# A change to a kernel

A Trainium2 kernel in raw Bass. Each change is traced through the code before it is run; then its result is given, and at the end why.

## The inputs

From the reference program:

~~~python
D_MODEL = 1024
BATCH = 1
SEQ = 1024
DEPTH = 1
D_MIX = D_MODEL
A_GROUPS = 8
A_GROUP_DIM = 64
A_WIDTH = A_GROUPS * A_GROUP_DIM
A_CONV = 3
DN_HEADS = 4
DN_HEAD_DIM = 128
DN_WIDTH = DN_HEADS * DN_HEAD_DIM
DN_CONV = 4
CHUNK = 64
D_FF = 2816
FF_CONV = 3
P_IN = 3 * A_WIDTH + 4 * DN_WIDTH + 2 * DN_HEADS
N_MOD = 6
EPS = 1e-6
kernel_name = "hybrid_shortconv_gdn_convffn_adaln"
_drawn_inputs = setup_inputs
def setup_inputs(seed: int = 0) -> dict:
    key = jax.random.key(seed)
    ks = jax.random.split(key, 20)
    f32 = jnp.float32
    def nrm(k, shape, s):
        return jax.random.normal(k, shape, f32) * s
    def gain(k, shape):
        return 1.0 + 0.02 * jax.random.normal(k, shape, f32)
    dt = jnp.exp(jax.random.uniform(ks[10], (DEPTH, DN_HEADS), f32, math.log(1e-3), math.log(1e-1)))
    return {
        'x': nrm(ks[0], (BATCH, SEQ, D_MODEL), 1.0),
        'c': nrm(ks[1], (BATCH, D_MODEL), 1.0),
        'ada_w': nrm(ks[2], (DEPTH, D_MODEL, N_MOD * D_MODEL), 0.5 * D_MODEL ** -0.5),
        'ada_b': nrm(ks[3], (DEPTH, N_MOD * D_MODEL), 0.02),
        'norm1_w': gain(ks[4], (DEPTH, D_MODEL)),
        'w_in': nrm(ks[5], (DEPTH, D_MODEL, P_IN), D_MODEL ** -0.5),
        'conv_a_w': nrm(ks[6], (DEPTH, A_CONV, A_WIDTH), A_CONV ** -0.5),
        'norm_a_w': gain(ks[7], (DEPTH, A_WIDTH)),
        'conv_qkv_w': nrm(ks[8], (DEPTH, DN_CONV, 3 * DN_WIDTH), DN_CONV ** -0.5),
        'a_log': jnp.log(jax.random.uniform(ks[9], (DEPTH, DN_HEADS), f32, 1.0, 16.0)),
        'dt_bias': dt + jnp.log(-jnp.expm1(-dt)),
        'norm_dn_w': gain(ks[11], (DEPTH, DN_HEAD_DIM)),
        'w_out': nrm(ks[12], (DEPTH, D_MIX, D_MODEL), D_MIX ** -0.5),
        'norm2_w': gain(ks[13], (DEPTH, D_MODEL)),
        'w_up': nrm(ks[14], (DEPTH, D_MODEL, 2 * D_FF), D_MODEL ** -0.5),
        'conv_ff_w': nrm(ks[15], (DEPTH, FF_CONV, 2 * D_FF), FF_CONV ** -0.5),
        'w_down': nrm(ks[16], (DEPTH, D_FF, D_MODEL), D_FF ** -0.5),
        'norm_f_w': gain(ks[17], (D_MODEL,)),
    }
def setup_inputs(seed=0):
    import zlib
    import numpy as np
    out = dict(_drawn_inputs(seed))
    spreads = {}
    factors = {'norm1_w': 6.676,
     'norm_a_w': 8.0,
     'a_log': 3.026,
     'norm_dn_w': 8.0,
     'norm2_w': 8.0,
     'norm_f_w': 2.887}
    for name, (base, spread) in spreads.items():
        noise = np.random.default_rng([zlib.crc32(name.encode()), seed]).standard_normal(out[name].shape)
        drawn = base * np.exp(spread * noise) if base else spread * noise
        out[name] = __import__('jax').numpy.asarray(drawn.astype(out[name].dtype))
    for name, factor in factors.items():
        out[name] = (out[name] * factor).astype(out[name].dtype)
    return out
~~~

## The kernel

This version passes the check below. Parts that the changes do not touch are left out, as marked.

~~~python
import math
from contextlib import ExitStack
import concourse.bass as bass
from concourse import mybir
F32 = mybir.dt.float32
F32R = mybir.dt.float32r
ALU = mybir.AluOpType
ACT = mybir.ActivationFunctionType
AX_X = mybir.AxisListType.X
P = 128
KIB = 1024
BANK = 512
def ds(start, n):
    return bass.ds(start, n)
def build_program(nc, x, c, ada_w, ada_b, norm1_w, w_in, conv_a_w, norm_a_w, conv_qkv_w, a_log,
# ... lines 16 to 20 left out
    NH = a_log.shape[1]
    KT = D // P
    TT = L // P
# ... lines 24 to 27 left out
    GROUP = 64
    LEVELS = 7
    SUB = 16
    NB = P // SUB
    assert (L, D, AT, NH, DNW) == (1024, 1024, 4, 4, NH * P) and FT % 2 == 0
    ctx = ExitStack()
    with ctx:
        base = 16512 + 64
# ... lines 36 to 49 left out
        def small(name, shape, dt=F32):
            n = 4 * math.prod(shape)
            t = sb(name, cursor[0], shape, dt)
            cursor[0] += (n + 31) // 32 * 32
            assert cursor[0] <= 229344, cursor
            return t
        ident = small("ident", [P])
        ones = small("ones", [P])
        causal = small("causal", [P])
# ... lines 59 to 61 left out
        B_LEVELS = list(range(int(math.log2(SUB)), LEVELS))
        LB = len(B_LEVELS)
# ... lines 64 to 81 left out
        ba = small("ba", [TT, 2 * NH])
        w_ba = small("w_ba", [KT, 2 * NH])
        gate_rows = small("gate_rows", [2, NH])
        g = small("g", [TT, NH])
        beta = small("beta", [TT, NH])
        neg_beta = small("neg_beta", [TT, NH])
        tmp_g = sb("tmp_g", o_w + 52 * KIB + 4 * LEVELS * P, [TT, NH])
        tmp_m = sb("tmp_m", o_w + 52 * KIB + 4 * LEVELS * P + 128, [TT, NH])
        gate_by_head = sb("gate_by_head", cursor[0] - 4 * (TT * NH * 3 + 2 * NH + KT * 2 * NH + TT * 2 * NH),
# ... lines 91 to 97 stand in the diff
        rows_b = sb("rows_b", o_w + 24 * KIB + 512, [P])
        rows_c = sb("rows_c", o_w + 24 * KIB + 1024, [P])
# ... lines 100 to 114 left out
        ada_sum = small("ada_sum", [6, P])
        p1 = sb("p1", o_sum, [BANK])
        def dn(name, n, slots=None):
            shape = [NH, P] if slots is None else [slots, NH, P]
            return sb(name, o_w + 2 * n * KIB, shape)
# ... lines 120 to 126 stand in the diff
        um = dn("um", 9, 2)
        um_done = dn("um_done", 11)
        kg = dn("kg", 12, 2)
        qd = dn("qd", 14, 2)
        att = dn("att", 16, 2)
        kd = dn("kd", 18, 2)
        rr = dn("rr", 20)
        vn = dn("vn", 21)
        st = dn("st", 22)
# ... lines 136 to 139 left out
        lower_lanes = sb("lower_lanes", o_w + 30 * KIB, [2, SUB, SUB])
# ... lines 141 to 185 left out
        grid_dram = nc.dram_tensor("grid_dram", [2, NH * TT, P], F32).ap()
# ... lines 187 to 189 left out
        def bank(n, count=1, width=None):
            v = ps[:, n:n + count, :].rearrange("p b n -> p (b n)")
            return v if width is None else v.rearrange("p (q n) -> p q n", n=width)
        def sem(name):
            return ctx.enter_context(nc.semaphore(name))
        def sems(name, count):
            return [sem(f"{name}{n}") for n in range(count)]
        class s:
# ... lines 198 to 212 left out
            tile_mm = sem("tile_mm")
            wo_raw_in = sem("wo_raw_in")
            dn_kc = sem("dn_kc")
# ... lines 216 to 251 left out
            dn_egb = sem("dn_egb")
            dn_kg = sem("dn_kg")
            dn_o = sem("dn_o")
            dn_qd = sem("dn_qd")
# ... lines 256 to 279 left out
            k_norm = sem("k_norm")
# ... lines 281 to 283 left out
            q_norm = sem("q_norm")
            z_taken = sems("z_taken", 2)
# ... lines 286 to 292 stand in the diff
            dn_kdec = sem("dn_kdec")
            dn_o_copied = sem("dn_o_copied")
            dn_t1 = sem("dn_t1")
            dn_t1_copied = sem("dn_t1_copied")
# ... lines 297 to 302 left out
            diag_moved = sem("diag_moved")
            lane_step = sem("lane_step")
# ... lines 305 to 323 left out
            gate_step = sem("gate_step")
# ... lines 325 to 365 left out
        AX, AC, AB, K, Q, V, Z = range(7)
# ... lines 367 to 382 left out
        def nth(pos, j):
            return j * NPOS + pos + 1
        def slot_free(pos, j):
            before = [p for p in range(pos) if W_SLOT[p] == W_SLOT[pos]]
            if before:
# ... lines 388 to 394 stand in the diff
        L_DONE = L_LOWER + 2 * (SUB - 1)
        (M_GRID, M_GATES) = (16, 32)
# ... lines 397 to 401 left out
        def wait_reuse(engine, sem, value):
            if not (isinstance(value, int) and value <= 0):
                engine.wait_ge(sem, value)
# ... lines 405 to 468 left out
        SUM_STEPS = 6
# ... lines 470 to 475 left out
        def _(sp):
# ... lines 477 to 501 left out
            sp.dma_start(gate_rows[:, 0, :], a_log.to_broadcast([P, NH])).then_inc(s.gate_rows_in, 16)
            sp.dma_start(gate_rows[:, 1, :], dt_bias.to_broadcast([P, NH])).then_inc(s.gate_rows_in, 16)
# ... lines 504 to 507 left out
            def load_w(pos, j):
# ... lines 509 to 512 left out
                else:
                    wait(s.w_lo_done, slot_free(pos, j))
                sp.dma_start(w_raw[:, slot, :, :],
                             columns).then_inc(raw_in(slot), 16)
            def load_ada(b, j):
                first = GT1 * P + (j * 8 + b) * P
                if b < 2:
                    wait(s.ada_mm, j)
                else:
                    wait(s.ada_summed, j * 8 + b - 1)
# ... lines 523 to 531 stand in the diff
                    load_w(AX, j + 1)
            load_w(AX, 0)
            sp.wait_ge(s.norm_lo, LO2)
            sp.wait_ge(s.norm_lo_odd, UNITS // 2)
            sp.wait_ge(s.ba_mm, UNITS)
# ... lines 537 to 547 stand in the diff
                sp.dma_start(kk_dram[hd, :, 0:P * P].rearrange("n (r c) -> r n c", c=P),
                             kk_rows[hd][:, :, :]).then_inc(s.diag_moved, 16)
            sp.wait_ge(s.diag_moved, M_KK_OUT)
            sp.wait_ge(s.w_lo_done, NH * NPOS)
            for m in range(2):
                blocks = kk_dram[2 * m:2 * m + 2, :, :].rearrange("h n (b e) -> (h n b) e", e=SUB * P + SUB)
                sp.dma_start(kk_lanes[:, m, :, :],
                             blocks[:, 0:SUB * P].rearrange("l (r c) -> l r c", c=P)[:, :, 0:SUB]
                             ).then_inc(s.diag_moved, 16)
            sp.wait_ge(s.lane_step, L_DONE)
            sp.dma_start(inv_dram.rearrange("(m h) n b r c -> (h n b) m (r c)", m=2),
                         inv_lanes[:, :, :, :].rearrange("p m r c -> p m (r c)")).then_inc(s.diag_moved, 16)
# ... lines 560 to 565 stand in the diff
                sp.dma_start(inv_rows[:, hd, 1:TT, :], inv_v[:, hd, 1:TT, :]).then_inc(s.diag_moved, 16)
            sp.wait_ge(s.mod_taken, NH)
            for n, column in enumerate((GT1, GT2)):
                sp.dma_start(gate_dram[n].rearrange("(k p) -> p k", p=P), mod[:, column:column + KT],
                             allow_slow_non_contiguous=True).then_inc(s.rows_moved, 16)
            sp.wait_ge(s.tile_mm, NH * NPOS)
            for k in range(KT):
                sp.dma_start(wo_raw_of(k), wout_v[:, k, :].rearrange("p (a n) -> p a n", n=BANK)
                             ).then_inc(s.wo_raw_in, 16)
            sp.wait_ge(s.ada_mm, NH)
# ... lines 576 to 581 stand in the diff
            sp.wait_ge(s.out_mm, 2 * TT)
            def load_up(f):
                raw, arrived = w_up_raw[f % 2], s.up_raw_in[f % 2]
# ... lines 585 to 639 left out
        def _(pool):
# ... lines 641 to 646 left out
            built(pool.affine_select(out=ident[:, :], in_=ident[:, :], compare_op=ALU.not_equal, fill=1.0,
                                     base=0, pattern=[[-1, P]], channel_multiplier=1))
# ... lines 649 to 652 left out
            built(pool.affine_select(out=causal[:, :], in_=ones[:, :], compare_op=ALU.is_ge, fill=0.0,
                                     base=0, pattern=[[1, P]], channel_multiplier=-1))
            gv = group_ones[:, :].rearrange("p (a n) -> p a n", n=GROUP)
            ov = ones[:, :].rearrange("p (a n) -> p a n", n=GROUP)
            built(pool.affine_select(out=gv, in_=ov, compare_op=ALU.is_ge, fill=0.0,
                                     base=0, pattern=[[-GROUP, P // GROUP], [0, GROUP]], channel_multiplier=1))
            built(pool.affine_select(out=gv, in_=gv, compare_op=ALU.is_ge, fill=0.0,
                                     base=GROUP - 1, pattern=[[GROUP, P // GROUP], [0, GROUP]],
                                     channel_multiplier=-1))
# ... lines 662 to 676 left out
            for n, width in enumerate((4, 2, 1)):
                pool.wait_ge(s.ada_first_step, n + 1)
                pool.tensor_tensor(a[:, 0:width, :], a[:, 0:width, :], a[:, width:2 * width, :],
                                   ALU.add).then_inc(s.ada_first_step, 1)
# ... lines 681 to 683 left out
            def ada_block(b, j):
                a, done = ada_raw[:, b % 2, :, :], (j * 8 + b) * 3
                pool.wait_ge(s.ada_in[b % 2], 16 * (4 * j + b // 2 + 1))
                pool.tensor_tensor(a, a, c_act[:, :].unsqueeze(2).to_broadcast([P, KT, P]),
                                   ALU.mult).then_inc(s.ada_step, 1)
                pool.wait_ge(s.ada_step, done + 1)
                pool.tensor_tensor(a[:, 0:4, :], a[:, 0:4, :], a[:, 4:8, :], ALU.add).then_inc(s.ada_step, 1)
                pool.wait_ge(s.ada_step, done + 2)
                pool.tensor_tensor(a[:, 0:2, :], a[:, 0:2, :], a[:, 2:4, :], ALU.add).then_inc(s.ada_step, 1)
                pool.wait_ge(s.ada_step, done + 3)
# ... lines 694 to 702 stand in the diff
                    proj_lo(AX, j + 1)
# ... lines 704 to 713 stand in the diff
                pool.tensor_tensor(kg[:, slot, :, :], kc[:, :, :], egb[:, :, :], ALU.mult).then_inc(s.dn_kg, 1)
                wait_reuse(pool, s.dn_o, n - 1)
                pool.wait_ge(s.q_norm, NH)
                pool.tensor_tensor(qd[:, slot, :, :], q_t[:, :, ds(n * P, P)], egb[:, :, :],
                                   ALU.mult).then_inc(s.dn_qd, 1)
            def ya_lo(k):
                pool.wait_ge(s.ya_hi, k + 1)
                pool.tensor_tensor(h[:, :, 1, ds(k, 1), :].rearrange("p t a n -> p (a t) n"),
                                   a_t[:, ds(k, 1), :].rearrange("p a (t n) -> p (a t) n", n=P),
                                   h[:, :, 0, ds(k, 1), :].bitcast(F32).rearrange("p t a n -> p (a t) n"),
                                   ALU.subtract).then_inc(s.ya_lo, 1)
# ... lines 725 to 727 left out
            def yb_lo(hd):
                pool.wait_ge(s.yb_hi, hd + 1)
                pool.tensor_tensor(h[:, :, 1, AT + hd, :], q_t[:, hd, :].rearrange("p (t n) -> p t n", n=P),
                                   h[:, :, 0, AT + hd, :].bitcast(F32), ALU.subtract).then_inc(s.yb_lo, 1)
# ... lines 732 to 734 left out
            for index, lev in enumerate(B_LEVELS):
# ... lines 736 to 739 left out
                built(pool.affine_select(out=m, in_=m, compare_op=ALU.is_ge, fill=0.0, base=-b,
                                         pattern=[[-2 * b, nb], [0, b]], channel_multiplier=1))
                built(pool.affine_select(out=m, in_=m, compare_op=ALU.is_ge, fill=0.0, base=2 * b - 1,
                                         pattern=[[2 * b, nb], [0, b]], channel_multiplier=-1))
            m = level_mask[:, LB, :].rearrange("p (b n) -> p b n", n=SUB)
            built(pool.memset(m, 1.0))
            built(pool.affine_select(out=m, in_=m, compare_op=ALU.is_ge, fill=0.0, base=0,
                                     pattern=[[-SUB, NB], [0, SUB]], channel_multiplier=1))
            built(pool.affine_select(out=m, in_=m, compare_op=ALU.is_ge, fill=0.0, base=SUB - 1,
                                     pattern=[[SUB, NB], [0, SUB]], channel_multiplier=-1))
# ... lines 750 to 844 left out
        def _(act):
# ... lines 846 to 871 left out
            for u in range(UNITS):
                wait(s.norm_hf, u + 1)
                act.activation(unit(h, 0, u), hf_unit(u), ACT.Copy).then_inc(s.norm_hi, 1)
            wait(s.gates_in, 1)
            act.activation(tmp_g[:, :, :], tmp_g[:, :, :], ACT.Exp).then_inc(s.gate_act, 1)
            act.activation(beta[:, :, :], ba[:, :, 0:NH], ACT.Exp, scale=-1.0).then_inc(s.gate_act, 1)
            wait(s.gate_rows_in, 32)
            act.activation(gate_rows[:, 0, :], gate_rows[:, 0, :], ACT.Exp).then_inc(s.gate_act, 1)
            wait(s.gate_act, 1)
            act.activation(tmp_g[:, :, :], tmp_g[:, :, :], ACT.Ln, bias=one_col[:, 0:1]).then_inc(s.gate_act, 1)
            def tap(dst, src, weights, col, done):
                act.activation(dst, src, ACT.Copy, scale=weights[:, ds(col, 1)]).then_inc(done, 1)
            def inverse_norm(n, scale, bias):
# ... lines 885 to 887 left out
                if bias is None:
                    act.activation(sq[:, :], sq[:, :], ACT.Exp, scale=-0.5).then_inc(s.stat_rs, 1)
                else:
# ... lines 891 to 896 stand in the diff
                proj_hi(AC, j, j * NPOS)
                wait(s.tile_mm, j * NPOS + 1)
                act.activation(flat(a_t, j), bank(T_BANK[AX], 2), ACT.Copy).then_inc(s.ax_taken, 1)
# ... lines 900 to 902 left out
                proj_hi(K, j)
# ... lines 904 to 907 left out
                wait(s.tile_mm, j * NPOS + 4)
# ... lines 909 to 916 left out
                wait(s.tile_mm, j * NPOS + 5)
                tap(flat(q_t, j), bank(T_BANK[Q], 2), col_b, C_QKV + 3 * 3 * NH + j, s.conv_tapped)
                proj_hi(Z, j)
                wait(s.conv_step, 11 * j + 8)
                act.activation(flat(q_t, j), flat(q_t, j), ACT.Silu).then_inc(s.silu_done, 1)
                wait(s.tile_mm, j * NPOS + 6)
                tap(flat(v_t, j), bank(T_BANK[V], 2), col_b, C_QKV + 3 * 3 * NH + 2 * NH + j, s.conv_tapped)
                inverse_norm(3 * j + 1, 1.0, None)
# ... lines 925 to 930 stand in the diff
                                       bank(KK_BANK[index], 2), ACT.Copy).then_inc(s.kk_copied, 1)
# ... lines 932 to 940 stand in the diff
                for half in range(2):
                    act.activation(flat(z_t, j)[:, half * BANK:(half + 1) * BANK], bank(T_BANK[Z] + half),
# ... lines 943 to 947 left out
            def dn_vc(n):
                wait_reuse(act, s.dn_r, n)
# ... lines 950 to 975 stand in the diff
                if c:
                    act.wait_ge(s.dn_o, n - 1)
                    act.activation(q_t[:, :, ds((n - 2) * P, P)], bank(7, 1, P), ACT.Copy).then_inc(s.dn_o_copied, 1)
                if b:
                    act.wait_ge(s.dn_b, (n - 1) * B_STEPS + 3 * (LB - 1))
                    wait_reuse(act, s.dn_v, n - 1)
                    act.activation(um_done[:, :, 0:P // 2], um[:, 1 - slot, :, 0:P // 2],
                                   ACT.Copy).then_inc(s.dn_um_copied, 1)
            def ya_hi(k):
                act.activation(h[:, :, 0, ds(k, 1), :].rearrange("p t a n -> p (a t) n"),
                               a_t[:, ds(k, 1), :].rearrange("p a (t n) -> p (a t) n", n=P),
                               ACT.Copy).then_inc(s.ya_hi, 1)
            def wo_hi(k):
                wait(s.wo_gated, k + 1)
                act.activation(wo_part(k)[:, 0, :].rearrange("p (a n) -> p a n", n=BANK), wo_raw_of(k),
                               ACT.Copy).then_inc(s.wo_hi, 1)
            wait(s.tile_mm, NH * NPOS)
# ... lines 993 to 1210 left out
        def _(dve):
# ... lines 1212 to 1301 left out
            def conv_tap(dst, src, weight, lag, done):
                dve.scalar_tensor_tensor(out=dst[:, lag:L], in0=src[:, 0:L - lag], scalar=weight,
                                         in1=dst[:, lag:L], op0=ALU.mult, op1=ALU.add).then_inc(done, 1)
            def conv4(j, dst, src, kind):
# ... lines 1306 to 1311 left out
                conv_tap(dst, src, col_b[:, ds(col + 3 * NH, 1)], 2, s.conv_step)
                dve.wait_ge(s.conv_step, steps + 2)
                conv_tap(dst, src, col_b[:, ds(col, 1)], 3, s.conv_step)
            def squares_lo(store, j, n):
                dve.wait_ge(*((s.ya_raw, j + 1), (s.silu_done, 3 * j + 1), (s.silu_done, 3 * j + 2))[n])
                dve.wait_ge(*((s.q_norm, j), (s.ya_norm, j + 1), (s.k_norm, j + 1))[n])
                dve.tensor_tensor(sq[:, :], flat(store, j), flat(store, j), ALU.mult).then_inc(s.sq_raw, 1)
                dve.wait_ge(s.sq_raw, 3 * j + n + 1)
# ... lines 1320 to 1325 stand in the diff
                gates = gate_lanes[:, 0, :, :]
                dve.tensor_tensor(lower_lanes[:, :, :, :], gates.unsqueeze(2).to_broadcast([P, 2, SUB, SUB]),
                                  gates.unsqueeze(3).to_broadcast([P, 2, SUB, SUB]),
                                  ALU.subtract).then_inc(s.lane_step, 1)
            def lane_beta():
                dve.wait_ge(s.lane_step, L_EXP)
                dve.tensor_tensor(lower_lanes[:, :, :, :], lower_lanes[:, :, :, :],
                                  gate_lanes[:, 1, :, :].unsqueeze(3).to_broadcast([P, 2, SUB, SUB]),
                                  ALU.mult).then_inc(s.lane_step, 1)
                dve.wait_ge(s.lane_step, L_SCALED)
                dve.wait_ge(s.tile_mm, NH * NPOS)
                dve.memset(inv_lanes[:, :, :, :], 0.0).then_inc(s.lane_step, 1)
                dve.wait_ge(s.lane_step, L_CLEAR)
                dve.memset(inv_lanes[:, :, :, :].rearrange("p m r c -> p m (r c)")[:, :, ::SUB + 1],
                           1.0).then_inc(s.lane_step, 1)
            def lane_inverse():
                dve.wait_ge(s.diag_moved, M_KK_IN)
                dve.wait_ge(s.lane_step, L_IDENT)
                dve.tensor_tensor(lower_lanes[:, :, :, :], lower_lanes[:, :, :, :], kk_lanes[:, :, :, :],
                                  ALU.mult).then_inc(s.lane_step, 1)
                for j in range(SUB - 1):
                    done = L_LOWER + 2 * j
                    rows, cols = SUB - 1 - j, j + 1
                    tmp = sub_tmp[:, :, 0:rows * cols].rearrange("p m (c i) -> p m c i", i=rows)
                    below = inv_lanes[:, :, 0:cols, j + 1:SUB]
                    dve.wait_ge(s.lane_step, done)
                    dve.tensor_tensor(tmp, inv_lanes[:, :, 0:cols, j:j + 1].to_broadcast([P, 2, cols, rows]),
                                      lower_lanes[:, :, j:j + 1, j + 1:SUB].to_broadcast([P, 2, cols, rows]),
                                      ALU.mult).then_inc(s.lane_step, 1)
                    dve.wait_ge(s.lane_step, done + 1)
                    dve.tensor_tensor(below, below, tmp, ALU.subtract).then_inc(s.lane_step, 1)
            def proj_round(j, last):
                if last:
# ... lines 1359 to 1364 stand in the diff
                dve.wait_ge(s.conv_tapped, 4 * j + 1)
                conv_tap(flat(a_t, j), cx[:, :], col_a[:, ds(C_CA + AT + j, 1)], 1, s.conv_step)
                dve.wait_ge(s.conv_step, 11 * j + 1)
                conv_tap(flat(a_t, j), cx[:, :], col_a[:, ds(C_CA + j, 1)], 2, s.conv_step)
                dve.wait_ge(s.conv_step, 11 * j + 2)
                dve.wait_ge(s.tile_mm, j * NPOS + 3)
                dve.tensor_tensor(flat(a_t, j), bank(T_BANK[AB], 2), flat(a_t, j), ALU.mult).then_inc(s.ya_raw, 1)
                squares_lo(a_t, j, 0)
                conv4(j, flat(k_t, j), bank(T_BANK[K], 2), 1)
                dve.wait_ge(s.stat_rs, 3 * j + 1)
                dve.scalar_tensor_tensor(out=flat(a_t, j), in0=flat(a_t, j), scalar=col_a[:, ds(C_NA + j, 1)],
                                         in1=sq[:, :], op0=ALU.mult, op1=ALU.mult).then_inc(s.ya_norm, 1)
                squares_lo(k_t, j, 1)
# ... lines 1378 to 1383 stand in the diff
                squares_lo(q_t, j, 2)
                if last:
# ... lines 1386 to 1388 left out
                dve.tensor_tensor(mod[:, ds(GT1 + j * 8, 8)], bank(6)[:, 0:8],
                                  col_a[:, ds(C_ADAB + GT1 + j * 8, 8)], ALU.add).then_inc(s.mod_taken, 1)
# ... lines 1391 to 1399 left out
            def by_head(t):
                return t.unsqueeze(2).to_broadcast([P, NH, P])
            def chunk_cols(t, n):
                return t[:, ds(n, 1), :].rearrange("p a h -> p (a h)")
            def all_heads(t):
                return t[:, :].unsqueeze(1).to_broadcast([P, NH, P])
            def level_b(n, slot, index, part):
                lev, mm_count, done = B_LEVELS[index], n * LB + index + 1, n * B_STEPS + 3 * index
# ... lines 1408 to 1416 left out
                if lev < LEVELS - 1:
                    tt = halves(tm[:, slot, :, :], lev)[:, 0, :, :]
                    dve.tensor_tensor(tt, tt, compact(bank(5)[:, 0:2 * P], lev), ALU.subtract).then_inc(s.dn_b, 1)
                    dve.tensor_tensor(u, u, u_update, ALU.subtract).then_inc(s.dn_b, 1)
                else:
                    wait_reuse(dve, s.dn_v, n)
                    dve.tensor_tensor(halves(um_done[:, :, :], lev)[:, 1, :, :], u, u_update,
                                      ALU.subtract).then_inc(s.dn_b, 1)
            def spread(n, slot):
                dve.wait_ge(s.diag_moved, M_INV_FIRST if isinstance(n, int) and n == 0 else M_INV_REST)
                wait_reuse(dve, s.dn_b, (n - 1) * B_STEPS)
                wait_reuse(dve, s.dn_um_copied, n - 1)
                dve.tensor_tensor(um[:, slot, :, :].rearrange("p h (b i) -> p h b i", i=SUB),
                                  inv_rows[:, :, ds(n, 1), :].to_broadcast([P, NH, NB, SUB]),
                                  level_mask[:, LB:LB + 1, :].rearrange("p a (b i) -> p a b i", i=SUB)
                                  .to_broadcast([P, NH, NB, SUB]), ALU.mult).then_inc(s.dn_um, 1)
            def dn_step(n, slot, a, b, c):
                done = n * A_STEPS
                def after(step):
                    dve.wait_ge(s.dn_a, done + step)
                if a and not (isinstance(n, int) and n == 0):
                    spread(n, slot)
# ... lines 1439 to 1454 stand in the diff
                    dve.wait_ge(s.dn_dec, n + 1)
                    dve.tensor_tensor(dec[:, :, :], dec[:, :, :], all_heads(causal), ALU.mult).then_inc(s.dn_a, 1)
                if b:
                    level_b(n - 1, 1 - slot, 1, "P")
                if a:
                    after(A_MASK)
                    dve.wait_ge(s.dn_kk, n + 1)
                    dve.tensor_tensor(lt[:, slot, :, :], bank(1, 1, P), dec[:, :, :], ALU.mult).then_inc(s.dn_a, 1)
# ... lines 1463 to 1467 left out
                if a:
                    after(A_LT0)
                    dve.tensor_tensor(lt[:, slot, :, :], lt[:, slot, :, :], by_head(chunk_cols(beta, n)),
                                      ALU.mult).then_inc(s.dn_a, 1)
# ... lines 1472 to 1478 left out
                if a:
                    dve.wait_ge(s.dn_kt, n + 1)
                    wait_reuse(dve, s.dn_o, n - 1)
                    dve.tensor_tensor(att[:, slot, :, :], bank(2, 1, P), dec[:, :, :], ALU.mult).then_inc(s.dn_a, 1)
                if c and not (isinstance(n, int) and n == TT + 1):
                    dve.wait_ge(s.dn_s, n - 1)
                    for hd in range(NH):
                        dve.scalar_tensor_tensor(out=st[:, hd, :], in0=st[:, hd, :], scalar=cdec[:, slot, hd:hd + 1],
                                                 in1=bank(6, 1, P)[:, hd, :], op0=ALU.mult,
                                                 op1=ALU.add).then_inc(s.dn_st, 1)
                if b:
                    level_b(n - 1, 1 - slot, 2, "T")
                if a:
                    dve.wait_ge(s.dn_kdec, n + 1)
                    wait_reuse(dve, s.dn_s, n - 1)
# ... lines 1494 to 1499 stand in the diff
            dve.memset(st[:, :, :], 0.0).then_inc(s.dn_st, NH)
            dve.wait_ge(s.masks_ready, 1)
# ... lines 1502 to 1511 left out
            def wo_lo(k):
                dve.wait_ge(s.wo_hi, k + 1)
                dve.tensor_tensor(wo_part(k)[:, 1, :].rearrange("p (a n) -> p a n", n=BANK), wo_raw_of(k),
                                  wo_part(k)[:, 0, :].bitcast(F32).rearrange("p (a n) -> p a n", n=BANK),
                                  ALU.subtract).then_inc(s.wo_lo_late, 1)
            def yb_lo(hd):
                dve.wait_ge(s.yb_hi, hd + 1)
                dve.tensor_tensor(h[:, :, 1, AT + hd, :], q_t[:, hd, :].rearrange("p (t n) -> p t n", n=P),
                                  h[:, :, 0, AT + hd, :].bitcast(F32), ALU.subtract).then_inc(s.yb_lo, 1)
# ... lines 1521 to 1544 left out
            def late_sums(tt):
# ... lines 1546 to 1548 left out
                done = SUM_STEPS * i
# ... lines 1550 to 1684 left out
        def _(pe):
# ... lines 1686 to 1752 left out
            def kk_blocks(index):
                hd = KK_ORDER[index]
                pe.wait_ge(s.k_norm, hd + 1)
                if index < 2:
                    pe.wait_ge(s.stat_ln, 3 * NH - 1)
                    pe.wait_ge(s.mod_taken, NH - 1)
                    pe.wait_ge(s.lane_step, L_TAKEN)
# ... lines 1760 to 1764 left out
                    mm = pe.matmul(dst[:, n, :], keys, keys, start=True, stop=True)
                mm.then_inc(s.kk_mm, 1)
# ... lines 1767 to 1773 stand in the diff
                for half in range(2):
                    if half and between is not None:
                        between()
                    pe.wait_ge(*free[half])
                    mm = three_pass(bank(T_BANK[pos] + half),
                                    [(w_split[:, slot, 0, k, :], w_split[:, slot, 1, k, :],
                                      h_half(0, k, half), h_half(1, k, half)) for k in range(KT)])
                mm.then_inc(s.tile_mm, 1)
# ... lines 1782 to 1826 left out
            def level_t(lev, um_, pm, t_bank, done):
# ... lines 1828 to 1838 left out
                mm.then_inc(done, 1)
            def level_b(n, slot, index, part):
                done = n * B_STEPS + 3 * index
                if part == "P":
                    if index == 0:
                        pe.wait_ge(s.dn_t1_copied, n + 1)
                        pe.wait_ge(s.dn_a, n * A_STEPS + A_LT)
                    wait_reuse(pe, s.dn_b, done)
                    level_p(lt[:, slot, :, :], tm[:, slot, :, :], 4, s.dn_p_b)
                else:
# ... lines 1849 to 1860 stand in the diff
                    pe.wait_ge(s.dn_vc, n - 1)
                    pe.wait_ge(s.dn_kg, n - 1)
                    pe.wait_ge(s.dn_st, NH * (n - 1))
                    for hd in range(NH):
                        pe.transpose(bank(6, 1, P)[:, hd, :], vc[:, hd, :], ident[:, :])
# ... lines 1866 to 1870 left out
                if a:
                    pe.wait_ge(s.dn_kc, n + 1)
                    wait_reuse(pe, s.dn_a, (n - 1) * A_STEPS + A_LT0)
# ... lines 1874 to 1882 left out
                if a:
                    wait_reuse(pe, s.dn_a, n * A_STEPS)
                    pe.wait_ge(s.q_norm, NH)
                    heads(bank(2, 1, P), kc, q_t[:, :, ds(n * P, P)])
                if b:
                    level_b(n - 1, 1 - slot, 1, "T")
                if a:
                    for hd in range(NH):
# ... lines 1891 to 1897 stand in the diff
                if c:
                    pe.wait_ge(s.dn_vn, n - 1)
                    pe.wait_ge(s.dn_qd, n - 1)
# ... lines 1901 to 2067 left out
~~~

## The check

Each version is built for the chip and then run in the instruction-level simulator with its race detector on. The run must end, and the outputs must be finite and agree with the reference within bounds. A version can fail by a data race, a semaphore race, a deadlock, NaN or inf, wrong values, a read of memory that it has not written, or a refusal by the build. The simulator fills memory that was never written with NaN and refuses most reads of bytes that still belong to an earlier tile.

## Change 1, to the kernel above

~~~diff
--- before.py
+++ after.py
@@ -91,7 +91,7 @@
                        [2, NH * TT])
         gate_lanes = sb("gate_lanes", cursor[0] - 4 * (TT * NH * 3 + 2 * NH + KT * 2 * NH), [2, 2, SUB])
         gate_grid = sb("gate_grid", o_w + 54 * KIB, [2, P])
-        gc = small("gc", [NH])
+        gate_sums = small("gate_sums", [NH, TT])
         kdec = small("kdec", [NH])
         cdec = small("cdec", [2, NH])
         rows_a = sb("rows_a", o_w + 24 * KIB, [P])
@@ -120,7 +120,7 @@
         kc = dn("kc", 0)
         egb = dn("egb", 1)
         dec = dn("dec", 2)
-        pm_a = dn("pm_a", 3)
+        gate_bc = dn("gate_bc", 3)
         pm_b = dn("pm_b", 4)
         lt = dn("lt", 5, 2)
         tm = dn("tm", 7, 2)
@@ -286,7 +286,6 @@
             dn_p_b = sem("dn_p_b")
             dn_gb = sem("dn_gb")
             dn_kt = sem("dn_kt")
-            dn_cum = sem("dn_cum")
             dn_a = sem("dn_a")
             dn_rr = sem("dn_rr")
             dn_dec = sem("dn_dec")
@@ -388,7 +387,7 @@
                 return nth(before[-1], j)
             last = max(p for p in range(NPOS) if W_SLOT[p] == W_SLOT[pos])
             return nth(last, j) - NPOS if pos == AX else j * NPOS
-        (A_DIAG, A_SUM, A_DIFF, A_MIN, A_KDIFF, A_MASK, A_LT0, A_LT, A_ATT, A_KD, A_CDEC) = range(1, 12)
+        (A_DIFF, A_MIN, A_KDIFF, A_MASK, A_LT0, A_LT, A_ATT, A_KD, A_CDEC) = range(1, 10)
         A_STEPS = A_CDEC
         B_STEPS = 3 * LB - 1
         (L_GRID, L_TAKEN, L_DIFF, L_MASKED, L_EXP, L_SCALED, L_CLEAR, L_IDENT, L_LOWER) = range(1, 10)
@@ -523,9 +522,26 @@
                 sp.dma_start(ada_raw[:, b % 2, :, :],
                              ada_v[:, :, ds(first, P)]).then_inc(
                                  s.ada_in[b % 2], 16)
+            def load_gates(n):
+                wait_reuse(sp, s.dn_egb, n)
+                wait_reuse(sp, s.dn_a, (n - 1) * A_STEPS + A_KDIFF)
+                sp.dma_start(gate_bc[:, :, :], grid_dram[0].rearrange("(a h t) n -> a h t n", a=1, t=TT)[:, :, n, :]
+                             .to_broadcast([P, NH, P])).then_inc(s.dn_gb, 16)
             def projection_loads(j, last):
                 for pos in range(1, NPOS):
+                    if last and pos == Q:
+                        sp.wait_ge(s.lane_step, L_TAKEN)
+                        sp.dma_start(grid_dram.rearrange("a r n -> r a n"), gate_grid[0:NH * TT, :, :]
+                                     ).then_inc(s.diag_moved, 16)
+                    if last and pos == V:
+                        sp.wait_ge(s.diag_moved, M_GRID)
+                        sp.dma_start(gate_lanes[:, :, :, :],
+                                     grid_dram.rearrange("a (m r) (b i) -> (r b) a m i", m=2, i=SUB)
+                                     ).then_inc(s.diag_moved, 16)
                     load_w(pos, j)
+                    if last and pos == Z:
+                        sp.wait_ge(s.tile_mm, nth(K, j))
+                        load_gates(0)
                     for b in ADA_AFTER[pos - 1]:
                         load_ada(b, j)
                 if not last:
@@ -537,11 +553,6 @@
             with sp.Fori(0, NH - 1) as j:
                 projection_loads(j, False)
             projection_loads(NH - 1, True)
-            sp.wait_ge(s.lane_step, L_TAKEN)
-            sp.dma_start(grid_dram.rearrange("a r n -> r a n"), gate_grid[0:NH * TT, :, :]).then_inc(s.diag_moved, 16)
-            sp.wait_ge(s.diag_moved, M_GRID)
-            sp.dma_start(gate_lanes[:, :, :, :], grid_dram.rearrange("a (m r) (b i) -> (r b) a m i", m=2, i=SUB)
-                         ).then_inc(s.diag_moved, 16)
             sp.wait_ge(s.lane_step, L_DIFF)
             for index, hd in enumerate(KK_ORDER):
                 sp.wait_ge(s.kk_copied, index + 1)
@@ -560,6 +571,7 @@
             sp.wait_ge(s.diag_moved, M_INV_OUT)
             inv_v = inv_dram.rearrange("h n b c i -> (b c) h n i")
             sp.dma_start(inv_rows[:, :, 0, :], inv_v[:, :, 0, :]).then_inc(s.diag_moved, 16)
+            load_gates(1)
             sp.wait_ge(s.diag_moved, M_INV_FIRST)
             sp.wait_ge(s.dn_um, 1)
             for hd in range(NH):
@@ -576,6 +588,8 @@
             sp.wait_ge(s.rows_moved, 32)
             sp.dma_start(gate_row[:, :], gate_dram[0].rearrange("(a n) -> a n", a=1).to_broadcast([P, D])
                          ).then_inc(s.rows_moved, 16)
+            for n in range(2, TT):
+                load_gates(n)
             for tt in range(0, TT, 2):
                 sp.wait_ge(*((s.dn_kc, TT) if tt < TH else (s.dn_vc, TT)))
                 sp.dma_start(x2[:, tt:tt + 2, :], x_pairs[:, tt:tt + 2, :]).then_inc(x_in(tt), 16)
@@ -694,9 +708,16 @@
                 if b == 0:
                     pool.wait_ge(s.ada_mm, j)
                 pool.tensor_tensor(ada_columns_of(b), a[:, 0, :], a[:, 1, :], ALU.add).then_inc(s.ada_summed, 1)
+            def lane_triangle():
+                pool.wait_ge(s.lane_step, L_DIFF)
+                pool.affine_select(out=lower_lanes[:, :, :, :], in_=lower_lanes[:, :, :, :], compare_op=ALU.is_ge,
+                                   fill=-30000.0, base=-1, pattern=[[0, 2], [-1, SUB], [1, SUB]],
+                                   channel_multiplier=0).then_inc(s.lane_step, 1)
             def proj_round(j, last):
                 for pos in range(1, NPOS):
                     proj_lo(pos, j)
+                    if last and pos == Z:
+                        lane_triangle()
                     for b in ADA_AFTER[pos - 1]:
                         ada_block(b, j)
                 if not last:
@@ -704,10 +725,6 @@
             with pool.Fori(0, NH - 1) as j:
                 proj_round(j, False)
             proj_round(NH - 1, True)
-            pool.wait_ge(s.lane_step, L_DIFF)
-            pool.affine_select(out=lower_lanes[:, :, :, :], in_=lower_lanes[:, :, :, :], compare_op=ALU.is_ge,
-                               fill=-30000.0, base=-1, pattern=[[0, 2], [-1, SUB], [1, SUB]],
-                               channel_multiplier=0).then_inc(s.lane_step, 1)
             def dn_a(n, slot):
                 wait_reuse(pool, s.dn_r, n - 1)
                 pool.wait_ge(s.dn_egb, n + 1)
@@ -891,6 +908,17 @@
                     act.activation(sq[:, :], sq[:, :], ACT.Exp, scale=-0.5, bias=bias[:, 0:1]).then_inc(s.stat_rs, 1)
             def flat(store, j):
                 return store[:, ds(j, 1), :].rearrange("p a n -> p (a n)")
+            def decays(n):
+                act.wait_ge(s.dn_gb, 16 * (n + 1))
+                wait_reuse(act, s.dn_qd, n)
+                wait_reuse(act, s.dn_kg, n)
+                wait_reuse(act, s.dn_a, n * A_STEPS)
+                act.activation(egb[:, :, :], gate_bc[:, :, :], ACT.Exp).then_inc(s.dn_egb, 1)
+            def key_decays(n):
+                act.wait_ge(s.dn_a, n * A_STEPS + A_MIN)
+                act.activation(dec[:, :, :], dec[:, :, :], ACT.Exp).then_inc(s.dn_dec, 1)
+                act.wait_ge(s.dn_a, n * A_STEPS + A_KDIFF)
+                act.activation(kdec[:, :], kdec[:, :], ACT.Exp).then_inc(s.dn_kdec, 1)
             def squares_of(store, j, n):
                 act.activation(sq_hi[:, :], flat(store, j), ACT.Square).then_inc(s.sq_hi_done, 1)
             def proj_round(j, last):
@@ -925,6 +953,10 @@
                 if not last:
                     proj_hi(AX, j + 1)
                 else:
+                    act.wait_ge(s.lane_step, L_MASKED)
+                    act.activation(lower_lanes[:, :, :, :], lower_lanes[:, :, :, :], ACT.Exp).then_inc(s.lane_step, 1)
+                    decays(0)
+                    key_decays(0)
                     for index, hd in enumerate(KK_ORDER):
                         act.wait_ge(s.kk_mm, index + 1)
                         act.activation(kk_rows[hd][:, :, :].rearrange("p t n -> p (t n)"),
@@ -932,9 +964,6 @@
                 wait(s.silu_done, 3 * j + 2)
                 wait(s.k_norm, j + 1)
                 squares_of(q_t, j, 2)
-                if last:
-                    act.wait_ge(s.lane_step, L_MASKED)
-                    act.activation(lower_lanes[:, :, :, :], lower_lanes[:, :, :, :], ACT.Exp).then_inc(s.lane_step, 1)
                 wait(s.conv_step, 11 * j + 11)
                 act.activation(flat(v_t, j), flat(v_t, j), ACT.Silu).then_inc(s.silu_done, 1)
                 wait(s.tile_mm, j * NPOS + 7)
@@ -950,26 +979,18 @@
                 act.activation(vc[:, :, :], v_t[:, :, ds(n * P, P)], ACT.Copy).then_inc(s.dn_vc, 1)
             def dn_step(n, slot, a, b, c):
                 if a:
-                    wait_reuse(act, s.dn_p_b, LB * (n - 1))
-                    act.activation(lt[:, slot, :, :], g[:, ds(n, 1), :].rearrange("p a h -> p (a h)").unsqueeze(2)
-                                   .to_broadcast([P, NH, P]), ACT.Copy).then_inc(s.dn_gb, 1)
                     wait_reuse(act, s.dn_kt, n)
                     wait_reuse(act, s.dn_kg, n)
                     act.activation(kc[:, :, :], k_t[:, :, ds(n * P, P)], ACT.Copy).then_inc(s.dn_kc, 1)
-                    act.wait_ge(s.dn_cum, n + 1)
-                    wait_reuse(act, s.dn_qd, n)
-                    wait_reuse(act, s.dn_a, n * A_STEPS)
-                    act.activation(egb[:, :, :], bank(0, 1, P), ACT.Exp).then_inc(s.dn_egb, 1)
+                    if not (isinstance(n, int) and n == 0):
+                        decays(n)
                 if c:
                     act.wait_ge(s.dn_r, n - 1)
                     act.activation(rr[:, :, :], bank(6, 1, P), ACT.Copy).then_inc(s.dn_rr, 1)
                 if b:
                     dn_vc(n - 1)
-                if a:
-                    act.wait_ge(s.dn_a, n * A_STEPS + A_MIN)
-                    act.activation(dec[:, :, :], dec[:, :, :], ACT.Exp).then_inc(s.dn_dec, 1)
-                    act.wait_ge(s.dn_a, n * A_STEPS + A_KDIFF)
-                    act.activation(kdec[:, :], kdec[:, :], ACT.Exp).then_inc(s.dn_kdec, 1)
+                if a and not (isinstance(n, int) and n == 0):
+                    key_decays(n)
                 if a:
                     act.wait_ge(s.dn_t1, n + 1)
                     act.activation(tm[:, slot, :, :], bank(0, 1, P), ACT.Copy).then_inc(s.dn_t1_copied, 1)
@@ -1320,6 +1341,18 @@
                 dve.wait_ge(s.sq_hi_done, 3 * j + n + 1)
                 dve.tensor_tensor(sq_lo[:, :], sq[:, :], sq_hi[:, :].bitcast(F32),
                                   ALU.subtract).then_inc(s.sq_ready, 1)
+            def chunk_gates(n):
+                done, sums = n * A_STEPS, gate_sums[:, :, ds(n, 1)]
+                dve.wait_ge(s.dn_gb, 16 * (n + 1))
+                if isinstance(n, int) and n == 0:
+                    dve.wait_ge(s.gate_step, 11)
+                wait_reuse(dve, s.dn_a, done)
+                dve.tensor_tensor(dec[:, :, :], gate_bc[:, :, :], sums.to_broadcast([P, NH, P]),
+                                  ALU.subtract).then_inc(s.dn_a, 1)
+                dve.wait_ge(s.dn_a, done + A_DIFF)
+                dve.tensor_scalar(dec[:, :, :], dec[:, :, :], 0.0, None, ALU.min).then_inc(s.dn_a, 1)
+                dve.tensor_tensor(kdec[:, :].unsqueeze(2), gate_bc[:, :, P - 1:P], sums,
+                                  ALU.subtract).then_inc(s.dn_a, 1)
             def lane_gates():
                 dve.wait_ge(s.diag_moved, M_GATES)
                 dve.wait_ge(s.w_lo_done, NH * NPOS)
@@ -1359,6 +1392,8 @@
                     dve.wait_ge(s.lane_step, L_GRID)
                     dve.tensor_copy(gate_grid[0:NH * TT, :, :].rearrange("p a n -> p (a n)"),
                                     bank(7)[0:NH * TT, 0:2 * P]).then_inc(s.lane_step, 1)
+                    dve.tensor_copy(gate_sums[:, :, :].rearrange("p h t -> p (h t)"),
+                                    bank(7)[:, 2 * P:2 * P + NH * TT]).then_inc(s.gate_step, 1)
                 dve.wait_ge(s.ax_taken, j + 1)
                 dve.wait_ge(s.tile_mm, j * NPOS + 2)
                 dve.tensor_tensor(cx[:, :], bank(T_BANK[AC], 2), flat(a_t, j), ALU.mult).then_inc(s.cx_ready, 1)
@@ -1378,6 +1413,7 @@
                 conv4(j, flat(q_t, j), bank(T_BANK[Q], 2), 0)
                 if last:
                     lane_gates()
+                    chunk_gates(0)
                 conv4(j, flat(v_t, j), bank(T_BANK[V], 2), 2)
                 dve.wait_ge(s.stat_rs, 3 * j + 2)
                 dve.tensor_tensor(flat(k_t, j), flat(k_t, j), sq[:, :], ALU.mult).then_inc(s.k_norm, 1)
@@ -1439,16 +1475,8 @@
                 if b:
                     level_b(n - 1, 1 - slot, 0, "P")
                 if a:
-                    dve.wait_ge(s.dn_egb, n + 1)
-                    dve.tensor_tensor(pm_a[:, :, :], bank(0, 1, P), all_heads(ident), ALU.mult).then_inc(s.dn_a, 1)
-                    after(A_DIAG)
-                    dve.tensor_reduce(gc[:, :], pm_a[:, :, :], AX_X, ALU.add).then_inc(s.dn_a, 1)
-                    after(A_SUM)
-                    dve.tensor_tensor(dec[:, :, :], bank(0, 1, P), by_head(gc[:, :]), ALU.subtract).then_inc(s.dn_a, 1)
-                    after(A_DIFF)
-                    dve.tensor_scalar(dec[:, :, :], dec[:, :, :], 0.0, None, ALU.min).then_inc(s.dn_a, 1)
-                    dve.tensor_tensor(kdec[:, :], bank(0, 1, P)[:, :, P - 1], gc[:, :],
-                                      ALU.subtract).then_inc(s.dn_a, 1)
+                    if not (isinstance(n, int) and n == 0):
+                        chunk_gates(n)
                 if b:
                     level_b(n - 1, 1 - slot, 0, "T")
                 if a:
@@ -1494,6 +1522,7 @@
                     dve.tensor_tensor(kd[:, slot, :, :], bank(3, 1, P), by_head(kdec[:, :]),
                                       ALU.mult).then_inc(s.dn_a, 1)
                     wait_reuse(dve, s.dn_st, NH * n)
+                    dve.wait_ge(s.dn_egb, n + 1)
                     dve.tensor_copy(cdec[:, slot, :], egb[:, :, P - 1]).then_inc(s.dn_a, 1)
             dve.wait_ge(s.tile_mm, NH * NPOS)
             dve.wait_ge(s.ada_mm, NH)
@@ -1767,7 +1796,9 @@
             def gate_rows_turned():
                 pe.wait_ge(s.gates_ready, 1)
                 pe.matmul(bank(7)[0:NH * TT, 0:P], gate_by_head[:, 0, :], causal[:, :], start=True, stop=True)
-                pe.transpose(bank(7)[0:NH * TT, P:2 * P], gate_by_head[:, 1, :], ident[:, :]).then_inc(s.lane_step, 1)
+                pe.transpose(bank(7)[0:NH * TT, P:2 * P], gate_by_head[:, 1, :], ident[:, :])
+                pe.matmul(bank(7)[:, 2 * P:2 * P + NH * TT], causal[:, :], gate_by_head[:, 0, :],
+                          start=True, stop=True).then_inc(s.lane_step, 1)
             def proj_tile(pos, j, free, between=None):
                 slot = W_SLOT[pos]
                 pe.wait_ge(s.w_lo_done, nth(pos, j))
@@ -1849,12 +1880,6 @@
                     pe.wait_ge(s.dn_b, done + 1)
                     level_t(B_LEVELS[index], um[:, slot, :, :], pm_b, 5, s.dn_t_b)
             def dn_step(n, slot, a, b, c):
-                if a:
-                    pe.wait_ge(s.dn_gb, n + 1)
-                    wait_reuse(pe, s.dn_t1_copied, n)
-                    for hd in range(NH):
-                        mm = pe.matmul(bank(0, 1, P)[:, hd, :], lt[:, slot, hd, :], causal[:, :], start=True, stop=True)
-                    mm.then_inc(s.dn_cum, 1)
                 if b:
                     level_b(n - 1, 1 - slot, 0, "P")
                 if c:
@@ -1891,7 +1916,7 @@
                         mm = pe.transpose(bank(3, 1, P)[:, hd, :], kc[:, hd, :], ident[:, :])
                     mm.then_inc(s.dn_kt, 1)
                     pe.wait_ge(s.dn_um, n + 1)
-                    pe.wait_ge(s.dn_a, n * A_STEPS + A_KDIFF)
+                    wait_reuse(pe, s.dn_t1_copied, n)
                     for hd in range(NH):
                         mm = pe.transpose(bank(0, 1, P)[:, hd, :], um[:, slot, hd, :], ident[:, :])
                     mm.then_inc(s.dn_t1, 1)
~~~

### Trace

1. The diff, in order.
   - `gc` [NH] becomes `gate_sums` [NH, TT]. `pm_a` becomes `gate_bc`, at the same place (o_w + 6 KiB, 2 KiB).
   - `dn_cum` goes. The A steps lose A_DIAG and A_SUM, so A_STEPS is 9.
   - SP: new `load_gates`. The grid round trip moves before the loads of Q and V in the last round. `load_gates(0)` follows Z, `load_gates(1)` follows the first inverse rows, and 2..7 precede the x2 loads.
   - Pool: the triangle mask moves behind `proj_lo(Z)`.
   - ACT: `decays` and `key_decays`; chunk 0 and the lane Exp now run before the kk copies. The copy into `lt` goes.
   - DVE: `chunk_gates`, the `gate_sums` copy out of bank 7, and a `dn_egb` wait before `cdec`.
   - PE: a third matmul into bank 7 columns 256:288. The cumulative matmul into bank 0 goes. The transpose into bank 0 waits on `dn_t1_copied`.

2. Do the step counts agree? Per chunk, DVE increments `dn_a` for DIFF, MIN, KDIFF, MASK, LT0, LT, ATT, KD and CDEC, nine in all. Chunk 0 ends at 9, chunk 1 at 18, chunk 7 at 72. The two dropped increments match the two dropped names, and the printed waits use names.

3. Are the values right? `causal[p,i]` is 1 for i >= p. The row matmul gives [h*TT+t, i], the inclusive sum over positions up to i. The new matmul, `causal` stationary and `gate_by_head` moving, gives [i, h*TT+t], the same sum in column form. `gate_sums` is [NH, TT] and takes columns 256:288 flat, so index h*8+t matches. `load_gates(n)` splits rows as (a h t) and picks t=n, giving [1, NH, P] broadcast to 128 partitions. `dec` is then cum[col] - cum[row], as `bank(0) - gc` was. The `kdec` operands are both [P, NH, 1], and the last column gives the chunk total. Any rounding difference on the diagonal is tiny, and a positive one is clamped by min 0.

4. Is bank 7 safe? It now holds 288 of 512 columns. All three outputs are complete in one pass, so a `start=True` that clears bits harms none of them. The copy of `gate_sums` comes after the copy that raises L_TAKEN, and `kk_blocks` waits only for L_TAKEN by name. Could PE overwrite columns 256:288 before the second copy? `kk_blocks` with index < 2 also waits `stat_ln` >= 11. The eleventh Ln is the K norm of round 3, fed by `squares_lo(k_t, 3, 1)`, which DVE issues after the copy. The Trainium skill's TensorE page calls the Vector queue strict FIFO, and the step counters on this queue rely on increments coming in order. A statistic for the A branch of round 3 likewise needs `ya_raw`, later in DVE order. The overwrite is closed by data that DVE itself makes later.

5. Who writes `gate_sums` before its first read? The copy does, incrementing `gate_step`, and `chunk_gates(0)` waits for 11. The earlier increments are in omitted lines. Fewer than ten would hang here, while more would weaken the wait. No printed line decides it.

6. Memory under the new early writes: `egb` is o_w+2..4 KiB, `dec` 4..6, `gate_bc` 6..8. SP waits `tile_mm` >= nth(K,3) = 21+3+1 = 25. A `w_split` slot is 2*8*128*4 = 8 KiB. The offset and `W_SLOT` are omitted, but `slot_free` gives AX a special last user earlier than Z, which fits a first slot whose last user is K. ACT and DVE both wait `dn_gb`, so they inherit SP's wait. Where `kk_rows` lies is omitted, so an overlap of it with this range cannot be tested.

7. Does the SP move deadlock? Before load Q of round 3, SP waits L_TAKEN, which needs L_GRID from PE. DVE waits L_GRID before consuming AC, and therefore before AB and K. The place of the `gate_rows_turned` call on PE is omitted; a place behind tile Q would close a cycle. Such a place would have hung already. V waits M_GRID, a DMA already issued. Z then waits for tile K, whose load was issued earlier.

8. ACT's new block: before it come `proj_hi(Z)`, the Silu of q, the tap of v and the K norm. It waits L_MASKED, which needs Pool past `proj_lo(Z)` and DVE past `conv4(q)` and `lane_gates`. `lane_gates` wants `w_lo_done` 28, met by Z, whose hi half ACT has already issued. `decays(0)` wants `dn_gb` 16 from SP. `key_decays(0)` wants `dn_a` 2 then 3, and `chunk_gates(0)` waits for nothing from ACT beyond that point. Pool's mask sits before later ada blocks, and L_DIFF does not need those blocks. No cycle is printed.

9. Reloading `gate_bc`: `load_gates(1)` waits `dn_egb` 1 and `dn_a` 3, so Exp, DIFF and KDIFF have read chunk 0. `load_gates(2)` waits 2 and 12; n=7 waits 7 and 57. Each transfer fully arrived before a reader could raise those values, so at most one transfer is in flight on `dn_gb`. The DMA page of the Trainium skill warns that two in flight may fill each other's count; here they are never two. The DRAM rows were complete at M_GRID, waited on by the same SP stream. Do chunks 2..7 starve behind SP's other waits? The printed ones are `dn_um` 1, `mod_taken`, `tile_mm`, `ada_mm` and `rows_moved`, none needing chunk 2. `dn_kc` TT for x2 comes after all gate loads.

10. Orders lost with the removed blocks. ACT's copy into `lt[slot]` waited `dn_p_b` >= LB*(n-1). DVE now writes `lt[slot]` first. For n=2 the old readers are PE's three P matmuls of chunk 0. DVE ran the P parts of that chunk in step 1, with `mm_count` up to 0*3+2+1 = 3 = LB*(2-1). The waiting lines are omitted, but that count names the same value.

11. Bank 0: `um` transposes wait `dn_t1_copied` >= n, the only remaining reader within the loop. At n=0 that wait vanishes. A projection read of bank 0 by ACT precedes its `kc` copy, and PE waits `dn_kc` >= 1. DVE's reads precede the spread, covered by `dn_um` >= 1. Both remain.

12. Buffers reused per chunk: `egb` waits `dn_qd`, `dn_kg` and `dn_a` 9n, so `cdec` has read it. `cdec` now has its own `dn_egb` wait. `dec` and `kdec` wait `dn_a` 9n, and `kd` waits `dn_kdec`. `gate_sums` adds 96 bytes; the aliases into `ba` and `w_ba` are computed before it and do not shift. The total cannot be formed.

13. Weighing: no printed line gives a fault. The riskiest new access is the early chunk-0 write at o_w+2..8 KiB while Q, V and Z tiles still run, closed by `sp.wait_ge(s.tile_mm, nth(K, j))` and carried by `dn_gb`. The remaining doubt is the unseen total behind 11, the home of `kk_rows`, and the slot layout. The forecast is a pass, with a data race as the likeliest alternative.

Verdict before the run: it passes the check (chance of passing: 78 in 100).

### Result

The version failed with a data race.

~~~text
RaceCondition: Single-core race (core 0)
READ(kc_111) without proper synchronization with prior op WRITE(kc_111) which is Activation instruction #146, but this READ is only synchronized with Activation instructions through #140.
Prior Instruction I-2199 : ACT Activation wait:S[k_norm]>=4 out=[dt.float32@kc_111_set:[[512, 128], [1, 512]]] in=[dt.float32@k_t_51_set:[[4096, 128], [1024, 4], [1, 128]], 0, 1, 0] func=ActivationFunctionType.Copy  update:S[dn_kc]++1
Current Instruction I-1176 :  PL TensorTensor wait:S[dn_egb]>=1 out=[dt.float32@kg_120_set:[[1024, 128], [1, 512]]] in=[dt.float32@kc_111_set:[[512, 128], [1, 512]], dt.float32@egb_112_set:[[512, 128], [1, 512]]] op=AluOpType.mult  update:S[dn_kg]++1
~~~

## Trying a fix

The message has Pool's `kg` multiply, waiting only on `dn_egb` >= 1, read `kc`. The prior write is ACT's #146, the chunk 0 copy with update `dn_kc`; the read is ordered only behind ACT through #140. Before the change ACT ran the `kc` copy first and the `egb` Exp after it, so `dn_egb` n+1 also vouched for `kc`. Now `decays(0)` runs in `proj_round`, ahead of the copy in `dn_step`, so `dn_egb` reaches 1 too early. That hoist set it off. For n >= 1 `decays(n)` still follows the copy. Pool must wait for `dn_kc` n+1 itself; moving `decays(0)` back would undo the early start. The other printed consumers need no mending: PE has its own `dn_kc` wait, `qd` waits `q_norm`, and `cdec` reads only `egb`.

~~~diff
--- before.py
+++ after.py
@@ -729,4 +729,5 @@
                 wait_reuse(pool, s.dn_r, n - 1)
                 pool.wait_ge(s.dn_egb, n + 1)
+                pool.wait_ge(s.dn_kc, n + 1)
                 pool.tensor_tensor(kg[:, slot, :, :], kc[:, :, :], egb[:, :, :], ALU.mult).then_inc(s.dn_kg, 1)
                 wait_reuse(pool, s.dn_o, n - 1)
~~~

`dn_kc` n+1 is raised by the very copy that Pool reads, and ACT issues that copy after waiting `tile_mm` >= 28, so the first writes to `kg` and `qd` follow that wait too. No cycle arises: the copy for chunk n needs only `dn_kt` and `dn_kg` at n. No count or space changes. The remaining risk is a second fault behind this one, perhaps another order that chunk 0's `dn_egb` or the removed cumulative matmul carried through left-out lines. Chance of passing: 80 in 100.

The patched version passed the check.

The run confirms that the wait on `dn_kc` closes the reported race, and the check found no second fault behind it; the patched version was not run on a chip. It cures the fault and keeps all of the change. The forecast says the copy "needs only `dn_kt` and `dn_kg` at n"; the message also shows `wait:S[k_norm]>=4`, met without Pool's `kg`. That the first writes to `kg` and `qd` follow the `tile_mm` wait rests on left-out lines.

## Why change 1 failed

What decides the case is that a semaphore vouches only for what its increment follows. The Trainium skill's overview says that engines synchronize only through semaphores, and its PSUM page calls the ScalarE queue strict FIFO. That order on ACT, carried to Pool by its `dn_egb` wait, was the only printed cover the `kc` read had before the change.

A chip would be exposed too. Pool could form `kg` for chunk 0 from whatever those bytes held before the copy (not run).

The trace in hindsight. No step visited Pool's read of `kc` in `pool.tensor_tensor(kg[:, slot, :, :], kc[:, :, :], egb[:, :, :], ALU.mult)`. Step 8 followed ACT's early block only for deadlock. Step 12 asked whether old readers of `egb` had finished, and left out what Pool, released by the same increment, reads besides `egb`. Step 11 did check `dn_kc`, but only for PE. The unchecked assumption was that `dn_egb` >= 1 meant the same after the move.

Two printed places show otherwise: `decays(0)` in the last `proj_round`, and, in `dn_step`, the guard `if not (isinstance(n, int) and n == 0):` over `decays(n)`, placed after the `kc` copy.

Step 13 therefore named the wrong riskiest access: the early write at o_w+2..8 KiB, not the reader released by its semaphore. Step 9's list of SP's printed waits leaves out `sp.wait_ge(s.diag_moved, M_INV_FIRST)`, which needs only transfers already issued and nothing of chunk 2. Recounted, the values 25 in step 6 and 12 and 57 in step 9 hold, as does the growth of 96 bytes in step 12.

To carry over. When an increment moves earlier on its engine, visit every wait on that semaphore and list all operands read behind it; any operand written by an instruction that the increment used to follow and no longer follows needs another order, by a wait of its own or by one already there, and a peeled first trip must be checked separately.
